# A change to a kernel

A Trainium2 kernel in Tile. Each change is traced through the code before it is run; then its result is given, and at the end why.

## The inputs

From the reference program:

~~~python
D_MODEL = 1024
BATCH = 1
SEQ = 1024
DEPTH = 2
MEM_LEN = 256
N_MIXERS = 3
HEAD_DIM = 64
N_MIX_HEADS = 12
MIX_WIDTH = N_MIX_HEADS * HEAD_DIM
N_MEM_HEADS = 4
MEM_WIDTH = N_MEM_HEADS * HEAD_DIM
OUT_WIDTH = MIX_WIDTH + MEM_WIDTH
Q_BLOCK = 128
MLA_Q_RANK = 256
MLA_KV_RANK = 128
MLA_NOPE_DIM = 64
MLA_ROPE_DIM = 32
MLA_QK_DIM = MLA_NOPE_DIM + MLA_ROPE_DIM
MLA_V_DIM = 64
ROPE_THETA = 10000.0
MOBA_BLOCK = 256
MOBA_TOPK = 3
D_FF = 2816
CONV_WIDTH = 3
EPS = 1e-6
POS_OFFSET_MAX = 1024
FOX_IN = 3 * MIX_WIDTH + N_MIX_HEADS + MEM_WIDTH
MLA_IN = MLA_Q_RANK + MLA_KV_RANK + MLA_ROPE_DIM + MEM_WIDTH
MOBA_IN = 3 * MIX_WIDTH + MEM_WIDTH
kernel_name = 'hybrid_fox_mla_moba_memxattn_convffn'
~~~

The reference program's inputs, by name, type and shape:

~~~text
x: float32 [1, 1024, 1024]
mem: float32 [1, 256, 1024]
positions: int32 [1, 1024]
norm_mix: float32 [2, 1024]
norm_ffn: float32 [2, 1024]
w_out: float32 [2, 1024, 1024]
mem_norm: float32 [1024]
w_mem_kv: float32 [1024, 512]
mem_q_gain: float32 [2, 64]
mem_k_gain: float32 [2, 64]
fox_w_in: float32 [1, 1024, 2572]
fox_b_f: float32 [1, 12]
fox_q_gain: float32 [1, 64]
fox_k_gain: float32 [1, 64]
mla_w_in: float32 [1, 1024, 672]
mla_qa_norm: float32 [1, 256]
mla_kva_norm: float32 [1, 128]
mla_w_q_up: float32 [1, 256, 1152]
mla_w_kv_up: float32 [1, 128, 1536]
mla_q_gain: float32 [1, 96]
mla_k_gain: float32 [1, 96]
moba_w_in: float32 [0, 1024, 2560]
moba_q_gain: float32 [0, 64]
moba_k_gain: float32 [0, 64]
ffn_w_up: float32 [2, 1024, 5632]
ffn_conv_w: float32 [2, 3, 5632]
ffn_conv_b: float32 [2, 5632]
ffn_w_down: float32 [2, 2816, 1024]
~~~

## The kernel

This version passes the check below. Parts that the changes do not touch are left out, as marked.

~~~python
from contextlib import ExitStack, nullcontext
import concourse.bass as bass
import concourse.tile as tile
from concourse import mybir
from concourse._compat import with_exitstack
F32 = mybir.dt.float32
F32R = mybir.dt.float32r
BF16 = mybir.dt.bfloat16
I32 = mybir.dt.int32
AF = mybir.ActivationFunctionType
OP = mybir.AluOpType
AX = mybir.AxisListType.X
# ... lines 13 to 62 left out
def hybrid_kernel(ctx: ExitStack, tc: tile.TileContext, A, out):
# ... lines 64 to 94 left out
    psum = ctx.enter_context(tc.tile_pool(name="psum", bufs=2, space=PSUM))
    def psS():
        return psum.tile([P, 1024], F32, name="psS", tag="S", bufs=2)
    def psO():
        return psum.tile([P, 512], F32, name="psO", tag="O", bufs=1)
    def psX():
        return psum.tile([P, 512], F32, name="psX", tag="X", bufs=3)
    ps_turn = [0]
    def psB():
        ps_turn[0] = (ps_turn[0] + 1) % 4
        return psX() if ps_turn[0] else psO()
# ... lines 106 to 159 left out
    def gains():
# ... lines 161 to 164 left out
        px = psX()
        transpose(px[:, 0:16], rows, ident[:16, :16])
        nc.vector.tensor_copy(g_cols, px[:, 0:16])
# ... lines 168 to 184 left out
    def sumsq(acc, src, n):
        junk = small.tile([P, 1024], BF16, name="junk", bufs=1)
        nc.scalar.activation(junk[:, :n], src, AF.Square, accum_out=acc)
# ... lines 188 to 211 left out
    def slot(name="slot", dt=F32):
        return pl.slots.tile([P, 1024], dt, name=name, tag="slot")
# ... lines 214 to 223 left out
    def attention(heads, leads, offset=0, bg=None, fill={}):
        def maxpass(h):
            mA = small.tile([P, 12], F32, name="mA")
            def chunk(segs, n, col):
                px = psX()
                width = segs[0][2]
                for qt, k0, nk, off, mc, mw in segs:
                    mm(px[:, off:off + nk], h.max_q(qt), h.max_k(k0, nk), True, True)
                    if mw:
                        mm(px[:, off + mc:off + mc + mw], idb, mQ[:, :mw], False, True)
                nc.vector.tensor_reduce(mA[:, col:col + n],
                                        px[:, :n * width].rearrange("p (a b) -> p a b", a=n), axis=AX, op=OP.max)
            def final():
                if len(h.max_chunks) > 4:
                    nc.vector.tensor_tensor(mA[:, 4:8], mA[:, 4:8], mA[:, 8:12], op=OP.max)
                px = psX()
                transpose(px[:8, :P], mA[:, 0:8], ident)
                row = small.tile([8, P], F32R, name="mrow")
                nc.vector.tensor_scalar(row, px[:8, :P], -1.0, None, op0=OP.mult)
# ... lines 243 to 273 left out
        def av_units(h, g, ph, plo):
            half, parts = h.groups[g]
            def hi(i):
                if i == 0 and (g == 0 or h.groups[g - 1][0] != half):
                    h.o[half] = psO()
# ... lines 279 to 293 left out
        def evacuate(h, half):
# ... lines 295 to 300 left out
            if half == 1:
                r, b = divmod(h.row, 2)
                nc.sync.dma_start(pl.sum[r][8 * b:8 * b + 8, :], h.oh[64:65, :])
                if b:
                    nc.sync.dma_start(pl.OT[r][64:128, :], h.oh[0:64, :])
                    later.append([LATER[0], lambda: norm1(r)])
                    later.append([LATER[1], lambda: norm2(r, 0)])
                    later.append([LATER[2], lambda: norm2(r, 1)])
# ... lines 309 to 317 left out
        def norm2(r, half):
            raw = pl.OT[r]
            hs = slice(half * 512, half * 512 + 512)
            px = psX()
            mm(px, sel4, pl.rows[r][:, hs], True, True)
            mul("v", raw[:, hs], raw[:, hs], px)
# ... lines 324 to 327 left out
        later, pend, los = [], [], []
        with tc.high_priority(offset=offset):
# ... lines 330 to 335 left out
        def tick():
            for a in list(later):
                a[0] -= 1
                if a[0] <= 0:
                    later.remove(a)
# ... lines 341 to 390 left out
        while len(later) > 3:
            tick()
        pin[0] = False
        return [a[1] for a in sorted(later, key=lambda a: a[0])]
# ... lines 395 to 408 left out
    def load_T(src, Th, Tl, tl0, tl1, gcol, n, half):
        px = psX()
        for i in range(4):
            transpose(px[:n, i * P:(i + 1) * P], src(half * 4 + i), ident)
        hs = slice(half * 512, half * 512 + 512)
        nc.scalar.activation(Th[0:n, hs], px[:n, :], AF.Identity, scale=gcol)
        nc.vector.scalar_tensor_tensor(Tl[tl0:tl1, hs], px[:n, :], gcol, Th[0:n, hs].bitcast(F32),
# ... lines 416 to 454 left out
    class MemHead(Head):
# ... lines 456 to 461 left out
        def prep(self):
# ... lines 463 to 475 left out
            def kt():
                g = gc(f"mem_k{self.L}", HD)
                px = psX()
                for t in range(2):
                    transpose(px[:64, t * P:(t + 1) * P], kmem[:, t, h * HD:(h + 1) * HD], ident)
                nc.scalar.activation(KA[0:64, :MEM], px[:64, :256], AF.Identity, scale=g)
                nc.vector.scalar_tensor_tensor(KB[64:128, :MEM], px[:64, :256], g, KA[0:64, :MEM].bitcast(F32),
# ... lines 483 to 527 left out
    def out_proj(L, load_x, after, rest, raws, new_w):
        for half in range(2):
# ... lines 530 to 544 left out
            def add(t, pb):
                nc.vector.tensor_tensor(X[t][:, hs], X[t][:, hs], pb, op=OP.add)
                if half == 1:
                    after(t)
# ... lines 549 to 562 left out
                    for i, (l, r) in enumerate(terms(order[-1:], t)):
                        mm(pbs[t], l, r, False, i == 2)
                    add(t, pbs[t])
                t0 = 4
            for t in range(t0, NT):
                pb = psB()
                mm3(pb, terms(order, t))
                add(t, pb)
    class FFN:
        PRODUCTS = {1: ("A11", "B11", "a"), 6: ("S2", "T2", "b"), 2: ("A12", "B21", "a"), 7: ("S3", "T3", "b"),
                    5: ("S1", "T1", "c"), 4: ("A22", "T4", "d"), 3: ("S4", "B22", "c")}
        FIRST = (1, 2, 6, 7, 4, 5, 3)
        ORDER = (1, 4, 6, 5, 7, 2, 3)
        LOOK = 5
        def __init__(self, L, side):
            self.L, self.side, self.other = L, side, "left" if side == "right" else "right"
            self.rp, self.fc = open_pool("f_raw", 3, side=side), open_pool("f_const", 1, side=side)
            self.cw = self.fc.tile([P, 4, 2 * NCH], F32, name="cw")
            self.raws, self.ops, self.sums, self.GW = {}, {}, {}, {}
            for c, j in ((0, 1), (0, 0), (1, 1)):
                self.load_up(c, j)
            self.x47, self.t1, self.t2, self.x03, self.hx = (open_pool(n, 1, side=side)
                                                             for n in ("x47", "f_T1", "f_T2", "x03", "f_gain"))
            for t in range(NT):
                X[t] = (self.x03 if t < 4 else self.x47).tile([P, D], F32, name=f"x{t}")
            self.T1, self.T2 = (p.tile([P, 4, 512], F32, name="f_T") for p in (self.t1, self.t2))
            self.gain = self.hx.tile([P, D], F32, name="f_gain")
            row_bcast(self.gain, A["norm_ffn"][L], D)
            self.norm = Norm(lambda t: X[t], self.gain)
        def ready(self, t):
            self.norm.stats(t)
            nc.sync.dma_start(xr_d[t * P:(t + 1) * P, :], X[t])
            self.norm.scale(t, X[t])
            if t >= 4:
                u = t - 4
                b12, b22 = X[t][:, 0:512], X[t][:, 512:1024]
                sub("v", self.T1[:, u], b12, X[u][:, 0:512])
                sub("v", self.T2[:, u], b22, self.T1[:, u])
                sub("p", b12, b22, b12)
        def load_up(self, c, j):
            raw = self.rp.tile([P, ND, P], F32, name="f_raw")
            col = j * DFF + c * P
            nc.sync.dma_start(raw, A["ffn_w_up"][self.L][:, col:col + P].rearrange("(c p) j -> p c j", p=P))
            self.raws[c, j] = raw
        def blocks(self, c):
            A1, A2 = (self.raws[c, j] for j in range(2))
            return {"A11": A1[:, 0:4], "A12": A1[:, 4:8], "A21": A2[:, 0:4], "A22": A2[:, 4:8]}
        def make_sums(self, c, *names):
            b = self.blocks(c)
            s = self.sums.setdefault(c, {})
            for n in names:
                s[n] = self.sp.tile([P, 4, P], F32, name=f"f_{n}")
            for n in names:
                if n == "S1":
                    nc.vector.tensor_tensor(s[n], b["A21"], b["A22"], op=OP.add)
                elif n == "S2":
                    sub("v", s[n], s["S1"], b["A11"])
                elif n == "S3":
                    sub("p", s[n], b["A11"], b["A21"])
                else:
                    sub("p", s[n], b["A12"], s["S2"])
        def make_op(self, c, k, le="p"):
            n = self.PRODUCTS[k][0]
            src = self.sums[c][n] if n[0] == "S" else self.blocks(c)[n]
            op = self.op.tile([P, 2, 4, P], F32R, name="f_op")
            split(op[:, 0], op[:, 1], src, "a", le)
            self.ops[c, k] = op
        def taps(self):
            L = self.L
            raw = self.cr.tile([P, S], F32, name="f_cv")[0:2 * NCH, 0:512].rearrange("p (a b) -> p a b", a=4)
            nc.scalar.dma_start(raw[:, 0:3, :], A["ffn_conv_w"][L].rearrange("k (c j) -> c k j", j=P))
            nc.scalar.dma_start(raw[:, 3, :], A["ffn_conv_b"][L].rearrange("(c j) -> c j", j=P))
            px = psB()
            for k in range(4):
                transpose(px[:, k * 44:(k + 1) * 44], raw[:, k, :], ident[:44, :44])
            copy("v", self.cw, px[:, :176].rearrange("p (a b) -> p a b", a=4))
        def block(self, name):
            src = {"B11": lambda t: X[t][:, 0:512], "B21": lambda t: X[t][:, 512:1024],
                   "T3": lambda t: X[t + 4][:, 0:512], "B22": lambda t: X[t + 4][:, 512:1024],
                   "T1": lambda t: self.T1[:, t], "T2": lambda t: self.T2[:, t], "T4": lambda t: self.T2[:, t]}[name]
# ... lines 643 to 665 stand in the diff
            self.begun.add(acc)
# ... lines 667 to 672 stand in the diff
            def add(o, x, y):
                nc.vector.tensor_tensor(o, x, y, op=OP.add)
            if k == 1:
                self.p1 = self.pu.tile([P, 512], F32, name="f_p1")
                copy("a", self.p1, acc["a"])
            elif k == 6:
                self.u2 = self.pu.tile([P, 512], F32, name="f_u2", bufs=1)
                add(self.u2, acc["b"], self.p1)
            elif k == 2:
                self.cg = self.cr.tile([P, S], F32, name="f_cg")
                copy("a", self.cg[:, head], acc["a"])
            elif k == 7:
                self.u3 = self.pu.tile([P, 512], F32, name="f_u3", bufs=1)
                add(self.u3, acc["b"], self.p1)
                self.cv = self.cr.tile([P, S], F32, name="f_cv")
            elif k == 3:
                add(self.cg[:, tail], acc["c"], self.u2)
            self.done.add(k)
            for need, o, x in (({7, 5}, tail, "c"), ({7, 4}, head, "d")):
                if k in need and self.done >= need:
                    add(self.cv[:, o], acc[x], self.u3)
            if k in (4, 5, 7) and self.done >= {4, 5, 7}:
                self.val = self.conv(c, 1, self.cv)
            if k == 3:
                gate = self.conv(c, 0, self.cg)
                mul("v", self.val, gate, self.val)
                self.g[c] = self.val
                self.acc, self.begun, self.done = {}, set(), set()
        def conv(self, c, j, src):
            ch, cw = j * NCH + c, self.cw
            v = self.cvp.tile([P, S], F32, name="f_v")
            nc.scalar.activation(v, src, AF.Identity, bias=cw[:, 3, ch:ch + 1], scale=cw[:, 2, ch:ch + 1])
            for k in (1, 2):
                nc.vector.scalar_tensor_tensor(v[:, k:], src[:, :S - k], cw[:, 2 - k, ch:ch + 1], v[:, k:],
                                               op0=OP.mult, op1=OP.add)
            if j == 0:
                nc.scalar.activation(v, v, AF.Silu)
            return v
        def store(self, c):
            nc.sync.dma_start(g_d[c * P:(c + 1) * P, :], self.g.pop(c))
        def look(self, n):
            if n >= len(self.seq):
                return
            c, k = self.seq[n]
            i = n - 7 * c
            if i == (0 if c else 2):
                self.make_sums(c, "S1", "S2")
            self.make_op(c, k)
            if i == 2:
                self.make_sums(c, "S3", "S4")
            if i == (3 if c else 4) and c + 1 < NCH:
                self.load_up(c + 1, 0)
            if i == 5 and c + 2 < NCH:
                self.load_up(c + 2, 1)
        def run(self, finish):
# ... lines 728 to 766 stand in the diff
                    self.load_down(0, 0, 0)
                    self.load_down(0, 1, 0)
                if n == len(self.seq) - 4:
                    p_end = tc.cur_priority
                    self.dlook(0)
                if n == len(self.seq) - 3:
                    self.dlook(1)
            for p in self.pools[::-1]:
                p.release()
            self.even, self.odd, self.op2 = (open_pool(n, b, side=self.other) for n, b in
                                             (("f_even", 1), ("f_odd", 1), ("f_op2", 4)))
            self.slots = [[pool.tile([P, S], F32, name=f"f_d{i}") for i in range(8)] for pool in (self.even, self.odd)]
            if self.side == "left":
                self.slots = [s[::-1] for s in self.slots]
            xp = open_pool("f_x", 1, side=self.side)
            for t in range(NT) if self.side == "right" else range(NT - 1, -1, -1):
                X[t] = xp.tile([P, D], F32, name=f"f_x{t}")
            urgent = lambda: tc.high_priority(offset=tc.cur_priority - p_end)
            with urgent():
                for n in range(2, len(self.blocks_of[0])):
                    dma = self.load_down(0, n, 0)
                with tc.issue_after(dma.ins):
                    for n in range(len(self.blocks_of[0])):
                        self.load_down(0, n, 1)
                    for t in range(NT):
                        dma = nc.sync.dma_start(X[t], xr_d[t * P:(t + 1) * P, :])
                self.dlook(2)
            self.behind(*self.seq[-1])
            with tc.issue_after(dma.ins):
                self.store(NCH - 1)
            self.slots[0] += [self.cr.tile([P, S], F32, name=n) for n in ("f_cv", "f_cg")]
            for n, (s, k, i) in enumerate(self.dseq):
                if (s, k, i) == (len(self.blocks_of) - 1, 3, 0):
                    self.p_tail = tc.cur_priority
                self.down(s, k, i, finish)
                if n:
                    with urgent() if n < 4 else nullcontext():
                        self.dlook(n + 2)
            pin[0] = False
            for p in (self.op2, self.odd, self.even, self.cr, self.pu, self.sp, self.op):
                p.release()
            self.xp = xp
        def close(self):
            for p in (self.xp, self.cvp, self.rp2, self.fc, self.rp):
                p.release()
        DOWN = {1: ("A11", "B11", 0, True, (0, 0)), 5: ("S1", "T1", 1, True, (1, 1)), 6: ("S2", "T2", 0, False, (0, 1)),
                3: ("S4", "B22", 1, False, (0, 1)), 7: ("S3", "T3", 0, False, (1, 1)), 2: ("A12", "B21", 1, True, (0, 0)),
                4: ("A22", "T4", 0, False, (1, 0))}
        BLOCKS = (4, 4, 3)
        TURN = (((None, None, None, None, 0, 1, 2, 3), (4, 5, 6, 7, 8, 9, 0, 1), (4, 5, 6, 7, 8, 9)),
                (range(8), range(8), range(2, 8)))
        DS = ((("S1", "p1a"), ("S2", "p1b"), ("S3", "u3"), ("S4", "u2")),) * 2 + ((("S1", "p1a"), ("S2", "u3"), ("S3", "S4")),)
        def plan_down(self):
            self.blocks_of, c = [], 0
            for n in self.BLOCKS:
                self.blocks_of.append([c + 2 * i for i in range(n)])
                c += 2 * n
            self.dseq = [(s, k, i) for s, cs in enumerate(self.blocks_of) for k in self.DOWN for i in range(len(cs))]
            self.dops, self.dT, self.D, self.dtiles = {}, {}, {}, {}
        def sum_tile(self, n):
            if n not in self.dtiles:
                self.dtiles[n] = (self.sp.tile([P, 4, P], F32, name="f_" + n).rearrange("p a b -> p (a b)") if n[0] == "S"
                                  else self.pu.tile([P, 512], F32, name="f_" + n[:2], bufs=2 if n[0] == "p" else 1))
            return self.dtiles[n]
        def load_down(self, s, i, odd):
            if s >= len(self.blocks_of) or not 0 <= i < len(self.blocks_of[s]):
                return
            c = self.blocks_of[s][i] + odd
            for j, src in enumerate((g_d, A["ffn_w_down"][self.L])):
                if c == 0 or c == 2:
                    pool = self.rp2 if c and j else self.rp
                    raw = pool.tile([P, ND, P], F32, name="f_raw").rearrange("p a b -> p (a b)")
                else:
                    raw = self.slots[odd][self.TURN[odd][s][2 * i + j]]
                dma = nc.sync.dma_start(raw, src[c * P:(c + 1) * P, :])
                self.D[s, i, odd, j] = raw
            return dma
        def operand(self, s, i, name, j):
            h0, h1 = slice(0, 512), slice(512, 1024)
            e, o = (self.D.get((s, i, odd, j)) for odd in range(2))
            if name in ("A11", "B11"):
                return e[:, h0]
            if name in ("A21", "B12", "S3", "T3"):
                return e[:, h1]
            if name in ("A12", "B21"):
                return o[:, h0]
            if name in ("A22", "B22"):
                return o[:, h1]
            return self.dT[s, i, j]
        def down_sums(self, s, k, i):
            g, w = ({n: self.operand(s, i, n, j) for n in names} if k != 1 else None
                    for j, names in enumerate((("A11", "A12", "A21", "A22"), ("B11", "B12", "B21", "B22"))))
# ... lines 859 to 862 left out
            if k == 5:
                nc.vector.tensor_tensor(S_, g["A21"], g["A22"], op=OP.add)
                sub("v", T_, w["B12"], w["B11"])
            elif k == 6:
                sub("v", S_, S_, g["A11"])
                sub("v", T_, w["B22"], T_)
            elif k == 3:
                sub("v", S_, g["A12"], S_)
            elif k == 7:
                sub("v", g["A21"], g["A11"], g["A21"])
                sub("v", w["B12"], w["B22"], w["B12"])
            elif k == 2:
                sub("v", T_, w["B21"], T_)
# ... lines 876 to 880 left out
                hl = (self.op if n < 6 or n % 5 < 3 else self.op2).tile([P, 2, 4, P], F32R, name="f_op").rearrange(
                    "p a b c -> p a (b c)")
# ... lines 883 to 894 left out
        def down(self, s, k, i, finish):
# ... lines 896 to 898 left out
            if k == 1 and i == 0:
                two = [psS(), psS()]
                sets = [[t[:, a * 512:a * 512 + 512] for t in two for a in range(2)], [psB() for a in range(4)]]
# ... lines 902 to 920 left out
    pl.slots = slots = open_pool("slots", 18)
# ... lines 922 to 929 left out
    def load_w(c, after=lambda d: None):
        W = []
        n = 256 if c == 6 else 396 if c == 0 else 384
        for d in range(ND):
            after(d)
# ... lines 935 to 955 left out
    def project(W, t):
        n = W[0][0].shape[1]
        pb = psB()
# ... lines 959 to 1074 left out
    def mem_q_norm(ssm, tiles, t0=0, n=NT, eng="pp"):
# ... lines 1076 to 1106 left out
    for p in (wp, wr, hp):
        p.release()
# ... lines 1109 to 1127 left out
    for p in (pl.p, pl.pf, vp, qkp, l0):
        p.release()
# ... lines 1130 to 1136 left out
    wp.release()
    raws.release()
    slots.release()
# ... lines 1140 to 1153 left out
        return tc.high_priority(offset=max(tc.cur_priority - p, 0))
# ... lines 1155 to 1165 left out
            raw = ffn.rp.tile([P, ND, P], F32, name="f_raw").rearrange("p a b -> p (a b)")[:, :N1 + N2]
# ... lines 1167 to 1179 left out
    pl.slots = slots = open_pool("slots1", 9, side="right")
# ... lines 1181 to 1220 left out
    class Group:
# ... lines 1222 to 1239 left out
        def project(self, u):
            wh, wl = self.w[:, 0], self.w[:, 1]
            t2 = slice(2 * u, 2 * u + 2)
            pq, pk = psX(), psX()
# ... lines 1244 to 1249 left out
            copy("a", self.q[:, t2].rearrange("p t h d -> p (t h d)"), pq[:, :384])
# ... lines 1251 to 1255 left out
            copy("a", self.k[:, t2, :, 0:64], kv[:, :, :, 0:64])
            copy("a", self.vh[:, t2, :, 0:64], kv[:, :, :, 64:128])
            sub("v", self.vl[:, t2], kv[:, :, :, 64:128], self.vh[:, t2, :, 0:64].bitcast(F32))
# ... lines 1259 to 1300 left out
    def project1(t, a, n):
        pb = psB()
# ... lines 1303 to 1311 left out
    def latents_T(t0):
        px = psS()
        for c, g in enumerate(("qa0", "qa1", "kva")):
            pc = px[:, c * 256:(c + 1) * 256]
            for i in range(2):
                transpose(pc[:, i * P:(i + 1) * P], lat[t0 + i][:, c * P:(c + 1) * P], ident)
        for c, g in enumerate(("qa0", "qa1", "kva")):
            pc = px[:, c * 256:(c + 1) * 256]
# ... lines 1320 to 1358 left out
    def swap():
# ... lines 1360 to 1362 left out
        for p in (w1, xtp, hp):
            p.release()
        pl.pf, pl.p, pl.nplo = open_pool("pf1", 2), open_pool("p1", 3), 3
        pl.pools = [open_pool("gB", 1), open_pool("vB", 2), open_pool("qkB", 1)]
        gpools.append(pl.pools[0])
        vpools.append(pl.pools[1])
        qk_set(pl.pools[2], 1)
# ... lines 1370 to 1374 left out
    at = {r: i for i, r in enumerate(ORDER)}
# ... lines 1376 to 1400 left out
    def turn_over():
        for p in (vpools[0], gpools[0], gw, tmp, lt):
            p.release()
# ... lines 1404 to 1419 left out
    for p in pl.pools[::-1] + [pl.p, pl.pf, qkA, l1]:
        p.release()
# ... lines 1422 to 1428 left out
    for p in (wB, wA, raws, op_, slots):
        p.release()
    ffn.run(lambda t: nc.sync.dma_start(out_d[t * P:(t + 1) * P, :], X[t]))
    ffn.close()
    for p in (dram, small, const):
        p.release()
# ... lines 1435 to 1455 left out
~~~

## The check

Each version is built for the chip and then run in the instruction-level simulator with its race detector on. The run must end, and the outputs must be finite and agree with the reference within bounds. A version can fail by a data race, a semaphore race, a deadlock, NaN or inf, wrong values, a read of memory that it has not written, or a refusal by the build. The simulator fills memory that was never written with NaN and refuses most reads of bytes that still belong to an earlier tile. Tile gives a tile its slot at its first write; tiles of one tag take their slots in the order in which the code first writes them, while other ready work may be reordered; a deadlock over slots is found when the kernel is built.

## Change 1, to the kernel above

~~~diff
--- before.py
+++ after.py
@@ -643,23 +643,24 @@
             pool = open_pool("f_" + name, 1, side=self.other)
             self.pools.append(pool)
             B = self.B[name] = pool.tile([P, 2, 4, 512], F32R, name="f_" + name)
-            for t in range(4):
-                px = psB()
+            def piece(t):
+                px = psX()
                 for d in range(4):
                     transpose(px[:, d * P:(d + 1) * P], src(t)[:, d * P:(d + 1) * P], ident)
                 px = px.rearrange("p (d i) -> p d i", d=4)
                 hi, lo = (B[:, i, :, t * P:(t + 1) * P] for i in range(2))
                 copy("a", hi, px)
                 sub("v", lo, px, hi.bitcast(F32))
+            return [lambda t=t: piece(t) for t in range(4)]
         def bank(self, acc):
             if acc not in self.acc:
                 if acc in "ac":
-                    self.acc[acc] = psB()
+                    self.acc[acc] = psB() if self.later else psO()
                 else:
                     ab = psS()
                     self.acc.update(b=ab[:, 0:512], d=ab[:, 512:1024])
             return self.acc[acc]
-        def product(self, c, k):
+        def product(self, c, k, between=()):
             n, b, acc = self.PRODUCTS[k]
             op, B, o = self.ops.pop((c, k)), self.B[b], self.bank(acc)
             fresh = acc not in self.begun
@@ -667,6 +668,8 @@
             for d in range(4):
                 for i, (x, y) in enumerate(((0, 0), (0, 1), (1, 0))):
                     mm(o, op[:, x, d], B[:, y, d], fresh and d == 0 and i == 0, d == 3 and i == 2)
+                for f in between[d:d + 1]:
+                    f()
         def behind(self, c, k):
             acc = self.acc
             tail, head = slice(512, 1024), slice(0, 512)
@@ -728,39 +731,37 @@
             self.hx.release()
             self.op, self.sp, self.pu, self.cr = (open_pool(n, b, side=self.other) for n, b in
                                                   (("f_op", 6), ("f_S", 1), ("f_pu", 2), ("f_cr", 1)))
-            self.B, self.g, self.pools = {}, {}, []
+            self.B, self.g, self.pools, self.later = {}, {}, [], False
             self.acc, self.begun, self.done = {}, set(), set()
             self.seq = [(c, k) for c in range(NCH) for k in (self.ORDER if c else self.FIRST)]
             self.plan_down()
             pin[0] = True
             self.look(0)
-            self.block("B11")
+            for f in self.block("B11"):
+                f()
             self.taps()
             self.look(1)
-            self.block("B21")
             self.look(2)
             def negated_T4():
                 for u in range(4):
                     sub("pv"[u % 2], self.T2[:, u], X[u][:, 512:1024], self.T2[:, u])
                 self.x03.release()
-            def last_block():
-                self.block("B22")
+            def last_pools():
                 self.x47.release()
                 self.rp2, self.cvp = (open_pool(n, b, side=self.side) for n, b in (("f_raw4", 1), ("f_v", 3)))
-            first = [(lambda: self.block("T2"), lambda: self.look(3)),
-                     (negated_T4, lambda: self.block("T3"), lambda: self.look(4)),
-                     (lambda: self.block("T4"), self.t2.release, lambda: self.look(5), lambda: self.look(6)),
-                     (lambda: self.block("T1"), self.t1.release, lambda: self.look(7)),
-                     (last_block, lambda: self.look(8)),
-                     (lambda: self.look(9), lambda: self.look(10)),
-                     (lambda: self.look(11),)]
+            blocks = ("B21", "T2", "T3", "T4", "T1", "B22")
+            after = {1: negated_T4, 3: self.t2.release, 4: self.t1.release, 5: last_pools}
+            looks = ((3,), (4,), (5, 6), (7,), (8,), (9, 10), (11,))
             for n, (c, k) in enumerate(self.seq):
-                self.product(c, k)
+                self.later = c > 0
+                self.product(c, k, self.block(blocks[n]) if n < len(blocks) else ())
+                if n in after:
+                    after[n]()
                 if n == len(self.seq) - 1:
                     break
                 self.behind(c, k)
-                for f in first[n] if n < 7 else (lambda: self.look(n + self.LOOK),):
-                    f()
+                for m in looks[n] if n < 7 else (n + self.LOOK,):
+                    self.look(m)
                 if c and n - 7 * c == 2:
                     self.store(c - 1)
                 if n == len(self.seq) - 6:
~~~

### Trace

1. Hunks in order.
- `block`: still opens pool `f_<name>` and makes B, but returns four lambdas; each takes `psX()` (tag X, 3 banks) where it took `psB()`.
- `bank`: acc "a" and "c" take `psB() if self.later else psO()` (tag O, 1 bank).
- `product`: new argument `between`; after the three matmuls of each d, one piece is emitted.
- `run`: `self.later` starts False; B11 is drained at once; B21, T2, T3, T4, T1, B22 go between the matmuls of products 0 to 5; releases move to `after`, operand look-ahead to `looks`.

2. PSUM budget. S is 2 tiles of 4096 bytes, so 4 banks; O is 1 and X is 3; total 8, as before. No shape changes. A piece's px is 512 fp32 = 2048 bytes, one bank, as the Trainium skill's PSUM page demands of one matmul output.

3. Does each product find its B? `FIRST = (1, 2, 6, 7, 4, 5, 3)` asks, through PRODUCTS, for B11, B21, T2, T3, T4, T1, B22. B11 is drained before the loop. Product 0 (k=1) carries B21, product 1 (k=2, reads B21) carries T2, product 2 (k=6, T2) carries T3, product 3 (k=7, T3) carries T4, product 4 (k=4, T4) carries T1, product 5 (k=5, T1) carries B22, product 6 (k=3) reads B22 and carries `()`. Each block is traced complete one product ahead. The argument `self.block(blocks[n])` is evaluated before `product` runs, but registers a different name from the `self.B[b]` fetched inside, so nothing is replaced under the reader.

4. Are all four pieces emitted? d = 0..3 and `between[d:d+1]` give pieces 0, 1, 2, 3, the last after d=3's matmuls. With `()` the slice is empty. `t=t` binds the index; `src` and `B` are locals of one `block` call, so a later call cannot redirect them. Column slices `t * P:(t + 1) * P` for t=0..3 cover 0..511, and hi and lo cover both halves i=0,1. No unwritten column is left for `B[:, y, d]`.

5. Sources. Is T2 overwritten too early? `negated_T4` writes `self.T2[:, u]` and is `after[1]`, called once product 1 and hence all T2 pieces are traced. It reads `X[u][:, 512:1024]`, still held, then releases x03. X[0..3] was read by B11 (before the loop) and B21 (product 0): both earlier in trace. T3 reads `X[t + 4][:, 0:512]` in product 2 and T4 reads T2 after negation in product 3, then `self.t2.release`. T1 is read in product 4, then t1 goes. B22 reads X[4..7] in product 5, then `last_pools` releases x47. Tile adds the WAR ordering from these accesses. Every read precedes its release.

6. Pool stack. Opened on `side`: x47, f_T1, f_T2, x03, f_gain. Released: hx, x03, t2, t1, x47: still the reverse order. On the other side block pools open as B11, B21, T2, T3, T4, T1, B22 as before. Against the releases: T2 opens before x03 goes, T3 after it, T4 before t2 goes, T1 after it, B22 after t1 goes and before x47 goes. The old text had exactly those relations, so peak space is unchanged and no sum is needed.

7. Is cvp there when first used? `conv` is called from `behind` once {4, 5, 7} are done. In FIRST these finish at n=5 (k=5). The loop runs product 5, then `after[5]` = `last_pools`, then `behind`. So `self.cvp` exists. `rp2` is first used by `load_down` for c=2, far later.

8. Operands. Look calls: 0, 1, 2 up front, then 3 / 4 / 5, 6 / 7 / 8 / 9, 10 / 11, then n+5 with n=7 giving 12. No index is skipped or doubled. Product 2 pops op 2, made up front; product 5 pops op 5 from n=2. Most operands made by `look` outstanding after a trip: at n=2 they are 3..6, at n=6 they are 7..11, five against 6 buffers. In `look(4)` `make_op` for A22 precedes `load_up(1, 0)`, which reuses the raw slot; unchanged.

9. Tag O in c=0. `taps` may take O or X, depending on `ps_turn`; its px is read by the copy to cw before product 0 in trace. Product 0 makes "a" by `psO()`. It is read by `copy("a", self.p1, acc["a"])`, added to by k=2, then read by `copy("a", self.cg[:, head], acc["a"])` in behind at n=1. No later line of c=0 touches it. "c" is made at n=5 (k=5), again `psO()`, and needs that slot: its last user is four trips earlier. Could "a" and "c" overlap in one buffer? Under ORDER (1, 4, 6, 5, 7, 2, 3) they would, since "a" lives past k=5, but there `self.later` is `c > 0` and `psB()` is used; under FIRST they do not. The condition is set before `product`, so n=7 already sees True. This closes the most dangerous slot question.

10. Tag X inside an open group. While product 0 accumulates in O, pieces take X in rotation. Each X tile is finished by `copy("a", hi, px)` and `sub("v", lo, px, ...)`, neither of which waits on the running product. Piece 3 needs the slot of piece 0, whose evacuation is already traced. So PE waiting for a slot mid-product is waiting on ACT and DVE work with no return edge. The T3 pieces additionally may need x03's bytes, freed after `negated_T4` on Pool and DVE, which depends on T2's transposes traced in product 1. No cycle.

11. Accumulation. The PSUM page says `first_mm` clears bits over the whole bank and the quadrants written. Interleaved transposes write X banks; the groups sit in O ("a", "c") or S ("b", "d" in separate 512-column banks). No piece can clear a product's bits. This is also why the change from psB to psX in `piece` matters: psB would land on O every fourth time while "a" is open there.

12. Rotation for c ≥ 1. The run formerly made 28 block calls, 1 taps and 2 bank calls before c=1; now 1, so the phase shifts by 30, or 2 mod 4. For each c two tiles are taken: with four buffers, tiles of adjacent chunks differ, and one buffer comes back only two chunks later. If c=1's "a" lands on O, it waits for `add(self.cg[:, tail], acc["c"], self.u2)` at k=3, traced before product 7. In `down` four consecutive `psB()` take O once and X three times at any phase. Layer 1's other psB users, such as `project1`, also see the shifted phase; the evacuation lines of `project1` are left out, and nothing printed depends on the phase.

13. Engine legality. `copy("a")` and `sub("v")` keep their operands, with one PSUM input for the vector instruction. The Pool `sub` in `negated_T4` uses SBUF only. ACT and DVE gain no new instructions, only a later place in the trace for the evacuations of B21, T2, T3, T4, T1 and B22.

14. Weighing. The riskiest new access is "c" of chunk 0 reusing the only O bank of "a"; it is closed by the k=2 copy into `self.cg[:, head]` at n=1 together with FIRST placing k=5 at n=5. The remaining doubt is the shifted `ps_turn` against left-out code of the second layer. The forecast is that the version passes.

Verdict before the run: it passes the check (chance of passing: 89 in 100).

### Result

The version passed the check.

## Why change 1 passed

A near version deadlocked:

~~~text
DeadlockException: Deadlock detected!
Tile f_S1_7639 (needed by I-7641, InstTensorTensor from kernel.py::617) is waiting for a slot of tag 'f_S1' (without tag= or offset=, a tile's tag is its name) of pool 'f_S' (bufs=1); all of that tag's slots are held by f_S1_7496.
Tile psO_7504 (needed by I-7505, InstMatmult from kernel.py::84) is waiting for a slot of tag 'O' of pool 'psum' (bufs=1); all of that tag's slots are held by psO_7446.
[cut]
~~~

From that version to this one:

~~~diff
--- before.py
+++ after.py
@@ -656,5 +656,5 @@
             if acc not in self.acc:
                 if acc in "ac":
-                    self.acc[acc] = psB() if self.g else psO()
+                    self.acc[acc] = psB() if self.later else psO()
                 else:
                     ab = psS()
@@ -732,5 +732,5 @@
             self.op, self.sp, self.pu, self.cr = (open_pool(n, b, side=self.other) for n, b in
                                                   (("f_op", 6), ("f_S", 1), ("f_pu", 2), ("f_cr", 1)))
-            self.B, self.g, self.pools = {}, {}, []
+            self.B, self.g, self.pools, self.later = {}, {}, [], False
             self.acc, self.begun, self.done = {}, set(), set()
             self.seq = [(c, k) for c in range(NCH) for k in (self.ORDER if c else self.FIRST)]
@@ -754,4 +754,5 @@
             looks = ((3,), (4,), (5, 6), (7,), (8,), (9, 10), (11,))
             for n, (c, k) in enumerate(self.seq):
+                self.later = c > 0
                 self.product(c, k, self.block(blocks[n]) if n < len(blocks) else ())
                 if n in after:
~~~

The easiest break is `acc["a"]` and `acc["c"]` asking for the one O bank in the same chunk. Under `ORDER` = (1, 4, 6, 5, 7, 2, 3), "a" is read for the last time at k=2, and "c" is first needed at k=5, two products earlier. If both are O, "c" waits for a copy on ScalarE that needs the matmuls of k=2, and those stand behind the matmuls of k=5 in the tensor queue's order.

Here `self.acc[acc] = psB() if self.later else psO()`, with `self.later = c > 0` set before each product, gives two consecutive `psB()` turns per chunk from chunk 1 on, so at most one is O. In chunk 0 both are O, but `FIRST` puts k=2 at trip 1 and k=5 at trip 5.

The near version tested `self.g`. That dictionary is filled at k=3 and emptied by `self.store(c - 1)` after the third product of the next chunk. So "a" came from `psB()`, but at k=5 `self.g` was empty and "c" took `psO()`. "a" was then the only caller, one turn per chunk, so one chunk in four collides. The message's `psO_7504` waiting on `psO_7446` is likely that pair; the `f_S1` wait is likely a consequence. The rule, one slot of tag O held until its last reader, comes from the code and the message.

On a chip. No chip run of this version is shown, and a pass in the simulator leaves that open.

The trace in hindsight. The forecast was right. Step 9 decided it: it named the sharing of O by "a" and "c", saw that `ORDER` would make it fatal, and found `self.later` and `FIRST` as the protection; step 12 added that consecutive `psB()` tiles differ. Step 11 gives a wrong reason for the change from `psB` to `psX`: Tile would not give a piece the O slot while "a" holds it, so the fault there would be a wait over slots, as in the near version, and not cleared bits. The counts hold on recount: 31 `psB()` calls in chunk 0 before against 1 now, a shift of 30; at most five operands made by `look` waiting after a trip against 6 buffers; c's first use four trips after a's last. Step 12's remark on the second layer rested on left-out lines; the pass settles that doubt for the build and the simulator.

To carry over. When a change chooses an accumulator's PSUM tag by a run-time flag of the builder, evaluate the flag at each allocation of the chunk, not only the first, and check each tile's last reader against the next claim of a tag with one buffer under every product order.
